# A change to a kernel

A Trainium2 kernel in Tile. Each change is traced through the code before it is run; then its result is given, and at the end why.

## The inputs

From the reference program:

~~~python
D_MODEL = 1024
BATCH = 1
SEQ = 512
DEPTH = 2
HEAD_DIM = 64
N_HEADS = D_MODEL // HEAD_DIM
N_HEADS_A = N_HEADS // 4
N_HEADS_B = N_HEADS // 4
N_HEADS_C = N_HEADS - N_HEADS_A - N_HEADS_B
WIDTH_A = N_HEADS_A * HEAD_DIM
WIDTH_B = N_HEADS_B * HEAD_DIM
WIDTH_C = N_HEADS_C * HEAD_DIM
DIFF_DIM = HEAD_DIM // 2
ROPE_THETA = 500000.0
ROPE_FRACTION = 4
Q_BLOCK = 128
MOBA_BLOCK = 256
MOBA_TOPK = 3
MOBA_Q_CHUNK = 32
DILATED_PATTERNS = ((128, 1), (512, 4), (2048, 16))
SW_BLOCK = 128
D_FF = ((8 * D_MODEL // 3 + 255) // 256) * 256
CONV_WIDTH = 3
EPS = 1e-6
NEG_INF = -1e30
kernel_name = 'hybrid_diff_moba_dilated_block'
_drawn_inputs = setup_inputs
def setup_inputs(seed: int = 0) -> dict:
    key = jax.random.key(seed)
    ks = jax.random.split(key, 16)
    nrm = jax.random.normal
    return {
        'x': nrm(ks[0], (BATCH, SEQ, D_MODEL), jnp.float32),
        'positions': jnp.broadcast_to(jnp.arange(SEQ, dtype=jnp.int32)[None, :], (BATCH, SEQ)),
        'g_mix': 1.0 + 0.02 * nrm(ks[1], (DEPTH, D_MODEL), jnp.float32),
        'w_in': nrm(ks[2], (DEPTH, D_MODEL, 3 * D_MODEL), jnp.float32) * D_MODEL ** -0.5,
        'w_out': nrm(ks[3], (DEPTH, D_MODEL, D_MODEL), jnp.float32) * D_MODEL ** -0.5,
        'lambda_q1': 0.1 * nrm(ks[4], (DEPTH, DIFF_DIM), jnp.float32),
        'lambda_k1': 0.1 * nrm(ks[5], (DEPTH, DIFF_DIM), jnp.float32),
        'lambda_q2': 0.1 * nrm(ks[6], (DEPTH, DIFF_DIM), jnp.float32),
        'lambda_k2': 0.1 * nrm(ks[7], (DEPTH, DIFF_DIM), jnp.float32),
        'g_diff': 1.0 + 0.02 * nrm(ks[8], (DEPTH, HEAD_DIM), jnp.float32),
        'g_ffn': 1.0 + 0.02 * nrm(ks[9], (DEPTH, D_MODEL), jnp.float32),
        'w_up': nrm(ks[10], (DEPTH, D_MODEL, 2 * D_FF), jnp.float32) * D_MODEL ** -0.5,
        'conv_w': nrm(ks[11], (DEPTH, CONV_WIDTH, 2 * D_FF), jnp.float32) * CONV_WIDTH ** -0.5,
        'conv_b': 0.01 * nrm(ks[12], (DEPTH, 2 * D_FF), jnp.float32),
        'w_down': nrm(ks[13], (DEPTH, D_FF, D_MODEL), jnp.float32) * D_FF ** -0.5,
        'g_final': 1.0 + 0.02 * nrm(ks[14], (D_MODEL,), jnp.float32),
    }
def setup_inputs(seed=0):
    import zlib
    import numpy as np
    out = dict(_drawn_inputs(seed))
    spreads = {}
    factors = {'g_mix': 2.684,
     'lambda_q2': 6.561,
     'g_diff': 4.505,
     'g_ffn': 2.777,
     'conv_b': 5.673,
     'g_final': 2.871}
    for name, (base, spread) in spreads.items():
        noise = np.random.default_rng([zlib.crc32(name.encode()), seed]).standard_normal(out[name].shape)
        drawn = base * np.exp(spread * noise) if base else spread * noise
        out[name] = __import__('jax').numpy.asarray(drawn.astype(out[name].dtype))
    for name, factor in factors.items():
        out[name] = (out[name] * factor).astype(out[name].dtype)
    return out
~~~

## The kernel

This version passes the check below. Parts that the changes do not touch are left out, as marked.

~~~python
import math
from collections import deque
from contextlib import ExitStack
import numpy as np
import concourse.bass as bass
import concourse.tile as tile
from concourse import mybir
from concourse._compat import with_exitstack
F = mybir.dt.float32
FR = mybir.dt.float32r
I32 = mybir.dt.int32
AF = mybir.ActivationFunctionType
OP = mybir.AluOpType
S, D, DEPTH, DFF = 512, 1024, 2, 2816
NT = S // 128
KD = D // 128
NF = DFF // 128
HALF = NF // 2
EPS = 1e-6
THETA = 500000.0
NEG = -1e30
SC64 = 64.0 ** -0.5
SC32 = 32.0 ** -0.5
MAGIC = 1.5 * 2.0 ** 23
PI_IN = 3.1415925
RAW_BUFS, HL_BUFS, PAGES, QUADS = 3, 4, 23, 10
def _two_pi_parts():
    c1 = 6.25
    c2 = 34.0 / 1024.0
    rest = 2.0 * math.pi - c1 - c2
    e = math.floor(math.log2(abs(rest)))
    c3 = round(rest * 2.0 ** (4 - e)) * 2.0 ** (e - 4)
    return c1, c2, c3, rest - c3
def _inv_freq(rot):
    half = rot // 2
    j = np.arange(half, dtype=np.float32) * np.float32(2.0) / np.float32(rot)
    return np.power(np.float32(THETA), -j).astype(np.float32)
# ... lines 38 to 48 left out
def kernel_body(
# ... lines 50 to 65 left out
    w_down: bass.AP,
    g_final: bass.AP,
    rope_c: bass.AP,
    out: bass.AP,
):
    nc = tc.nc
    V, A, G, T = nc.vector, nc.scalar, nc.gpsimd, nc.tensor
    const = ctx.enter_context(tc.tile_pool(name="const", bufs=1))
    sb = ctx.enter_context(tc.tile_pool(name="sb", bufs=1))
    pp = ctx.enter_context(tc.tile_pool(name="pp", bufs=1, space=bass.MemoryType.PSUM))
    ctx.enter_context(tc.manual_schedule())
    def page(name, dtype=F, shape=(128, 512)):
        return sb.tile(list(shape), dtype, name=name, tag="pg", bufs=PAGES)
    def quad(name, dtype=FR):
        return sb.tile([128, 4, 512], dtype, name=name, tag="quad", bufs=QUADS)
    def bank(name, dtype=F, shape=(128, 512)):
        return pp.tile(list(shape), dtype, name=name, tag="ps", bufs=8)
    def stat(name, n=8):
        return sb.tile([128, 8], F, name=name, tag="stat", bufs=24)[:, :n]
    units = []
    def add_tok(w, l, rows, pieces):
        for r in rows:
            units.append(("t", w, l, r, pieces))
    def add_feat(w, l, c0):
        units.append(("f", w, l, c0, None))
    KTILES = [(0, 2), (2, 2), (4, 2), (6, 2)]
    DOWN = [[(0, 2), (2, 2), (4, 2), (6, 2), (8, 2), (10, 1)],
# ... lines 93 to 117 left out
    def emit_dma():
        u = n_dma[0]
        if u >= len(units):
            return
        n_dma[0] += 1
        kind, w, l, a, pieces = units[u]
        if kind == "t":
            k0, n = a
            raw = sb.tile([128, 2, 512], F, name="raw", tag="raw", bufs=RAW_BUFS)
            o = 0
            for c0, nc_ in pieces:
                nc.sync.dma_start(
                    out=raw[:, 0:n, o:o + nc_],
                    in_=w[l, k0 * 128:(k0 + n) * 128, c0:c0 + nc_].rearrange("(k p) c -> p k c", p=128))
                o += nc_
        else:
            raw = sb.tile([128, KD, 128], F, name="raw", tag="raw", bufs=RAW_BUFS)
            nc.sync.dma_start(out=raw, in_=w[l, :, a:a + 128].rearrange("(k p) c -> p k c", p=128))
        raws[u] = raw
    def emit_split():
        u = n_split[0]
        if u >= len(units):
            return
        while n_dma[0] <= u:
            emit_dma()
        n_split[0] += 1
        raw = raws.pop(u)
        kind, _, _, a, _ = units[u]
        shape = [128, 2, 512] if kind == "t" else [128, KD, 128]
        hi = sb.tile(shape, FR, name="whi", tag="whi", bufs=HL_BUFS)
        lo = sb.tile(shape, FR, name="wlo", tag="wlo", bufs=HL_BUFS)
        n = a[1] if kind == "t" else KD
        A.copy(hi[:, 0:n], raw[:, 0:n])
        V.tensor_tensor(out=lo[:, 0:n], in0=raw[:, 0:n], in1=hi[:, 0:n], op=OP.subtract)
        his[u], los[u] = hi, lo
        emit_dma()
    def use(n=1, ahead=2):
        u0 = n_used[0]
        n_used[0] += n
        while n_split[0] < min(len(units), u0 + max(n, 1 + ahead)):
            emit_split()
        return [(his.pop(u), los.pop(u)) for u in range(u0, u0 + n)]
    now, credit, ratio = [0.0], [0.0], [0.0]
# ... lines 161 to 163 left out
        def __init__(self, cost, fn, deps=()):
            self.cost, self.fn, self.deps, self.done = cost, fn, deps, None
        def ready(self, force):
            for s, lat in self.deps:
                if s.done is None or (not force and now[0] < s.done + lat):
                    return False
            return True
    def push(kind, cost, fn, deps=()):
        s = Step(cost, fn, tuple(deps))
        queues[kind].append(s)
        return s
    def run_one(force=False):
        for f in ([False, True] if force else [False]):
            for q in queues.values():
# ... lines 178 to 184 left out
        return False
    def tick(us):
        now[0] += us
        credit[0] = min(credit[0] + us * ratio[0], 2.0)
        while credit[0] > 0 and run_one():
            pass
    def drain(step):
        while step.done is None:
            assert run_one(True)
    X = [[const.tile([128, 512], F, name=f"x{t}_{c}") for c in range(2)] for t in range(NT)]
    def load_x(t):
        for c in range(2):
            nc.sync.dma_start(out=X[t][c], in_=x[0, t * 128:(t + 1) * 128, c * 512:(c + 1) * 512])
    gbc = {}
    def load_g(key, src):
        g = [page("gbc") for _ in range(2)]
        for c in range(2):
            s = src[c * 512:(c + 1) * 512]
            nc.sync.dma_start(out=g[c], in_=bass.AP(tensor=s.tensor, offset=s.offset, ap=[[0, 128], [1, 512]]))
        gbc[key] = g
    load_x(0)
    load_g(("mix", 0), g_mix[0])
    emit_dma()
    load_x(1)
    emit_dma()
    load_x(2)
    emit_dma()
    load_x(3)
    emit_dma()
    jp = const.tile([128, 128], I32, name="jp")
    G.iota(jp, pattern=[[1, 128]], base=0, channel_multiplier=-1)
    ident = const.tile([128, 128], F, name="ident")
    V.tensor_scalar(out=ident, in0=jp, scalar1=0.0, scalar2=None, op0=OP.is_equal)
    identr = const.tile([128, 128], FR, name="identr")
    V.tensor_copy(identr, ident)
    eps_t = const.tile([128, 1], F, name="eps_t")
    V.memset(eps_t, EPS)
    halfpi = const.tile([128, 1], F, name="halfpi")
    V.memset(halfpi, math.pi / 2)
    c_pos_t = const.tile([128, NT], I32, name="c_pos_t")
    nc.gpsimd.dma_start(out=c_pos_t, in_=positions[0].rearrange("(t p) -> p t", p=128))
    ropec = const.tile([128, 4], F, name="ropec")
    nc.gpsimd.dma_start(out=ropec, in_=rope_c)
    lam_in = const.tile([128, 4, DEPTH * 32], F, name="lam_in")
    for i, s in enumerate((lambda_q1, lambda_k1, lambda_q2, lambda_k2)):
        nc.gpsimd.dma_start(out=lam_in[:, i, :],
                            in_=bass.AP(tensor=s.tensor, offset=s.offset, ap=[[0, 128], [1, DEPTH * 32]]))
    gd = const.tile([128, DEPTH], F, name="gd")
    for l in range(DEPTH):
        for h in range(2):
            nc.gpsimd.dma_start(out=gd[64 * h:64 * h + 64, l:l + 1],
                                in_=g_diff[l:l + 1, :].rearrange("a p -> p a"))
    CP = _two_pi_parts()
    def sincos(ang, k, r, sin, cos, sign):
        V.tensor_scalar(out=k, in0=ang, scalar1=1.0 / (2.0 * math.pi), scalar2=MAGIC, op0=OP.mult, op1=OP.add)
        V.tensor_scalar(out=k, in0=k, scalar1=MAGIC, scalar2=None, op0=OP.subtract)
        src = ang
        for c in CP:
            V.scalar_tensor_tensor(out=r, in0=k, scalar=-c, in1=src, op0=OP.mult, op1=OP.add)
            src = r
        V.tensor_scalar(out=r, in0=r, scalar1=PI_IN, scalar2=-PI_IN, op0=OP.min, op1=OP.max)
        A.activation(sin, r, AF.Sin, scale=sign)
        V.scalar_tensor_tensor(out=k, in0=r, scalar=-1.0, in1=r, op0=OP.mult, op1=OP.max)
        A.activation(cos, k, AF.Sin, scale=-1.0, bias=halfpi)
    cc_t = const.tile([128, NT, 8], F, name="cc_t")
    sn_t = const.tile([128, NT, 8], F, name="sn_t")
    def rope_tokens():
        inv = _inv_freq(8)
        pos = stat("pos_t", NT)
        V.tensor_copy(pos, c_pos_t)
        ang = const.tile([128, NT, 4], F, name="ang_t")
        k = const.tile([128, NT, 4], F, name="k_t")
        r = const.tile([128, NT, 4], F, name="r_t")
        for j in range(4):
            V.tensor_scalar(out=ang[:, :, j], in0=pos, scalar1=float(inv[j]), scalar2=None, op0=OP.mult)
        sincos(ang, k, r, sn_t[:, :, 4:8], cc_t[:, :, 0:4], 1.0)
        V.tensor_copy(cc_t[:, :, 4:8], cc_t[:, :, 0:4])
        V.tensor_scalar(out=sn_t[:, :, 0:4], in0=sn_t[:, :, 4:8], scalar1=-1.0, scalar2=None, op0=OP.mult)
    cos_f = const.tile([128, 512], F, name="cos_f")
    sin_f = const.tile([128, 512], F, name="sin_f")
    def rope_features():
        pi = page("pos_i", I32)
        s = positions[0]
        nc.gpsimd.dma_start(out=pi, in_=bass.AP(tensor=s.tensor, offset=s.offset, ap=[[0, 128], [1, 512]]))
        ang, k, r = page("ang"), page("k"), page("r")
        V.tensor_copy(k, pi)
        V.tensor_scalar(out=ang, in0=k, scalar1=ropec[:, 0:1], scalar2=None, op0=OP.mult)
        sincos(ang, k, r, sin_f, cos_f, ropec[:, 1:2])
        V.tensor_scalar(out=sin_f, in0=sin_f, scalar1=ropec[:, 2:3], scalar2=None, op0=OP.mult)
        V.tensor_scalar(out=cos_f, in0=cos_f, scalar1=ropec[:, 2:3], scalar2=ropec[:, 3:4],
                        op0=OP.mult, op1=OP.add)
    m_causal = const.tile([128, 512], F, name="m_causal")
    m_dilated = const.tile([128, 512], F, name="m_dilated")
    dist = page("dist", I32)
    G.iota(dist, pattern=[[-1, 512]], base=384, channel_multiplier=1)
    def causal_mask():
        V.tensor_scalar(out=m_causal, in0=dist, scalar1=0.0, scalar2=NEG, op0=OP.is_lt, op1=OP.mult)
    def dilated_mask():
        d, c, w = page("d", I32), page("c"), page("w")
        V.tensor_scalar(out=c, in0=dist, scalar1=128.0, scalar2=None, op0=OP.is_le)
        for m in (3, 15):
            V.tensor_scalar(out=d, in0=dist, scalar1=m, scalar2=None, op0=OP.bitwise_and)
            V.tensor_scalar(out=w, in0=d, scalar1=0.0, scalar2=None, op0=OP.is_equal)
            V.tensor_tensor(out=c, in0=c, in1=w, op=OP.add)
        V.tensor_scalar(out=w, in0=dist, scalar1=0.0, scalar2=None, op0=OP.is_ge)
        V.tensor_tensor(out=c, in0=c, in1=w, op=OP.mult)
        V.tensor_scalar(out=m_dilated, in0=c, scalar1=0.0, scalar2=NEG, op0=OP.is_equal, op1=OP.mult)
        for n in (2, 3):
            V.tensor_scalar(out=w, in0=c, scalar1=float(n), scalar2=math.log(n) / SC64,
                            op0=OP.is_equal, op1=OP.mult)
            V.tensor_tensor(out=m_dilated, in0=m_dilated, in1=w, op=OP.add)
    nlam = const.tile([128, DEPTH], F, name="nlam")
    def lambdas():
        e = stat("lam_e", 4)
        scr = page("lam_scr")
        for l in range(DEPTH):
            sl = slice(32 * l, 32 * l + 32)
            for i in range(2):
                V.tensor_tensor_reduce(out=scr[:, 0:32], in0=lam_in[:, 2 * i, sl], in1=lam_in[:, 2 * i + 1, sl],
                                       op0=OP.mult, op1=OP.add, scale=1.0, scalar=0.0,
                                       accum_out=e[:, 2 * l + i:2 * l + i + 1])
        A.activation(e, e, AF.Exp)
        for l in range(DEPTH):
            lam_init = 0.8 - 0.6 * math.exp(-0.3 * l)
            V.tensor_tensor(out=nlam[:, l:l + 1], in0=e[:, 2 * l + 1:2 * l + 2], in1=e[:, 2 * l:2 * l + 1],
                            op=OP.subtract)
            V.tensor_scalar(out=nlam[:, l:l + 1], in0=nlam[:, l:l + 1], scalar1=-lam_init, scalar2=None, op0=OP.add)
            V.tensor_scalar(out=gd[:, l:l + 1], in0=gd[:, l:l + 1], scalar1=1.0 - lam_init, scalar2=None, op0=OP.mult)
    bones = const.tile([128, 128], F, name="bones")
# ... lines 314 to 316 left out
    convs = {}
    def load_conv(l):
        n = 2 * NF
        r1 = page("cv1", F, (128, 128))
        r2 = page("cv2", F, (128, 128))
        cw = conv_w[l].rearrange("w (f p) -> (w f) p", p=128)
        cb = conv_b[l].rearrange("(f p) -> f p", p=128)
        nc.gpsimd.dma_start(out=r1, in_=cw[0:128, :])
        nc.gpsimd.dma_start(out=r2[0:3 * n - 128, :], in_=cw[128:3 * n, :])
        nc.gpsimd.dma_start(out=r2[3 * n - 128:4 * n - 128, :], in_=cb)
        convs[l] = (r1, r2)
    def make_conv(l):
        r1, r2 = convs[l]
        m = 8 * NF - 128
        b = bank("cvp")
        T.transpose(b[:, 0:128], r1, ident)
        T.transpose(b[:, 128:128 + m], r2[0:m, :], ident[0:m, 0:m])
        t = sb.tile([128, 8 * NF], F, name="conv", tag="conv", bufs=1)
        A.copy(t, b[:, 0:8 * NF])
        convs[l] = t
    ssum = {}
    def square(t, c):
        if t not in ssum:
            ssum[t] = stat("ss", 2)
        scr = page("sqs")
        A.activation(scr, X[t][c], AF.Square, accum_out=ssum[t][:, c:c + 1])
    def rstd_of(t):
        ss = ssum.pop(t)
        r = stat("rstd", 4)
        V.tensor_scalar(out=r[:, 0:1], in0=ss[:, 0:1], scalar1=ss[:, 1:2], scalar2=1.0 / D, op0=OP.add, op1=OP.mult)
        A.activation(r[:, 1:2], r[:, 0:1], AF.Ln, bias=eps_t)
        A.activation(r[:, 1:2], r[:, 1:2], AF.Exp, scale=-0.5)
        y = r[:, 1:2]
        V.scalar_tensor_tensor(out=r[:, 2:3], in0=r[:, 0:1], scalar=EPS, in1=y, op0=OP.add, op1=OP.mult)
        V.tensor_scalar(out=r[:, 2:3], in0=r[:, 2:3], scalar1=y, scalar2=-0.5, op0=OP.mult, op1=OP.mult)
        V.tensor_scalar(out=r[:, 3:4], in0=r[:, 2:3], scalar1=1.5, scalar2=y, op0=OP.add, op1=OP.mult)
        return r[:, 3:4]
    hn = {}
    def norm(t, key):
        r = rstd_of(t)
        hn[t] = [page("hn") for _ in range(2)]
        for c in range(2):
            V.scalar_tensor_tensor(out=hn[t][c], in0=X[t][c], scalar=r, in1=gbc[key][c], op0=OP.mult, op1=OP.mult)
    hT = {}
    def new_hT():
        hT["hi"] = [quad("hTh") for _ in range(2)]
        hT["lo"] = [quad("hTl") for _ in range(2)]
    def hT_of(t):
        h = hn.pop(t)
        for c in range(2):
            b = bank("htp", F, (128, 4, 128))
            for k in range(4):
                T.transpose(b[:, k, :], h[c][:, 128 * k:128 * k + 128], ident)
            hi = hT["hi"][c][:, :, 128 * t:128 * t + 128]
            lo = hT["lo"][c][:, :, 128 * t:128 * t + 128]
            A.copy(hi, b)
            V.tensor_tensor(out=lo, in0=b, in1=hi, op=OP.subtract)
        now[0] += 0.9
    def three(o, ah, al, bh, bl, first, last):
        T.matmul(o, lhsT=ah, rhs=bh, start=first, stop=False)
        T.matmul(o, lhsT=ah, rhs=bl, start=False, stop=False)
        T.matmul(o, lhsT=al, rhs=bh, start=False, stop=last)
    def tok_mm(o, act, t, wts, ks, first, last):
        n = sum(len(k) for k in ks)
        i = 0
        for (wh, wl), kk in zip(wts, ks):
            for j, k in enumerate(kk):
                ah, al = act(k)
                sl = slice(128 * t, 128 * t + 128)
                three(o, ah[:, sl], al[:, sl], wh[:, j, :], wl[:, j, :], first and i == 0, last and i == n - 1)
                i += 1
        return n * 0.65
    def act_h(k):
        return hT["hi"][k // 4][:, k % 4, :], hT["lo"][k // 4][:, k % 4, :]
    def tok_group(name, evac, joint_first=False, hooks=None):
        banks = [bank(name) for _ in range(NT)]
        if joint_first:
            wts = use(4, 0)
            for t in range(NT):
                if hooks:
                    hooks(t)
                us = tok_mm(banks[t], act_h, t, wts, [(0, 1), (2, 3), (4, 5), (6, 7)], True, True)
                evac(t, banks[t])
                tick(us)
            return
        for i in range(4):
            wts = use()
            for t in range(NT):
                us = tok_mm(banks[t], act_h, t, wts, [(2 * i, 2 * i + 1)], i == 0, i == 3)
                if i == 3:
                    evac(t, banks[t])
                tick(us)
    def feat_group(name, halves=None):
        b = bank(name)
        (wh, wl), = use()
        for k in range(KD):
            ah, al = act_h(k)
            three_f(b, wh[:, k, :], wl[:, k, :], ah, al, k == 0, k == KD - 1)
            if k % 2:
                tick(1.3)
        return b
    def three_f(o, wh, wl, ah, al, first, last):
        T.matmul(o, lhsT=wh, rhs=ah, start=first, stop=False)
        T.matmul(o, lhsT=wh, rhs=al, start=False, stop=False)
        T.matmul(o, lhsT=wl, rhs=ah, start=False, stop=last)
    def add_x(t, c, b):
        V.tensor_tensor(out=X[t][c], in0=b, in1=X[t][c], op=OP.add)
    att = {}
    def start_attention(l):
        att.clear()
        att.update(l=l, last_v={}, fin={}, order=[])
    def qk_rope_tokens(t, b):
# ... lines 429 to 435 left out
        V.tensor_tensor(out=r[:, :, 0:4], in0=yv[:, :, 4:8], in1=sn_t[:, t, None, 0:4].to_broadcast([128, 16, 4]),
                        op=OP.mult)
        V.tensor_tensor(out=r[:, :, 4:8], in0=yv[:, :, 0:4], in1=sn_t[:, t, None, 4:8].to_broadcast([128, 16, 4]),
                        op=OP.mult)
        V.tensor_tensor(out=yv[:, :, 0:8], in0=yv[:, :, 0:8], in1=cc, op=OP.mult)
        V.tensor_tensor(out=yv[:, :, 0:8], in0=yv[:, :, 0:8], in1=r, op=OP.add)
        tiles = []
        for qk in range(2):
            w = sb.tile([128, 8, 128], FR, name="qkst", tag="qkst", bufs=2)
# ... lines 445 to 462 left out
    def rope_feature(b, name):
        sh, y = page("sh"), page("yf")
        V.stream_shuffle(out=sh, in_=b, mask=[(i + 8) % 16 if i < 16 else i for i in range(32)])
        V.tensor_tensor(out=y, in0=b, in1=cos_f, op=OP.mult)
        G.tensor_tensor(out=sh, in0=sh, in1=sin_f, op=OP.mult)
        V.tensor_tensor(out=y, in0=y, in1=sh, op=OP.add)
        hi, lo = page(name + "h", FR), page(name + "l", FR)
        A.copy(hi, y)
        V.tensor_tensor(out=lo, in0=y, in1=hi, op=OP.subtract)
        return hi, lo
    def softmax(ps, dst, i, mask, sc, acc):
        n = 128 * (i + 1)
        V.tensor_tensor_reduce(out=dst, in0=ps, in1=mask[:, 512 - n:512], op0=OP.add, op1=OP.min,
                               scale=-sc, scalar=3e38, accum_out=acc[0])
        A.activation(dst, dst, AF.Exp, scale=-1.0, bias=acc[0], accum_out=acc[1])
    def p_views(x3, x20, x1):
        return {3: x3, 2: x20[:, 0:384], 0: x20[:, 384:512], 1: x1}
    def add_pair(kind, pr, mixq, slot, vsrc, qk=None, mask=None, vdep=()):
        st = {}
        l = att["l"]
        order = att["order"]
        def score(i):
# ... lines 485 to 544 left out
        def value(j):
            if j == 0:
                st["o"] = bank("pv")
            for h in range(2):
                T.matmul(st["o"][64 * h:64 * h + 64, 128 * j:512], lhsT=vsrc(j, h), rhs=st["pt"][h, j],
                         start=j == 0, stop=j == NT - 1)
        def finish():
            o = st["o"]
            if slot == 0:
                att[mixq] = (quad("mixh"), quad("mixl"))
            mh, ml = att[mixq]
            A.copy(mh[:, slot, :], o)
            V.tensor_tensor(out=ml[:, slot, :], in0=o, in1=mh[:, slot, :], op=OP.subtract)
        def finish_diff0():
            sq = page("osq")
            A.activation(sq, st["o"], AF.Square)
            st["sq"] = sq
        def finish_diff1():
            o = st["o"]
            if slot == 0:
                att[mixq] = (quad("mixh"), quad("mixl"))
            mh, ml = att[mixq]
            v = bank("ov")
            T.matmul(v, lhsT=bones, rhs=st["sq"], start=True, stop=True)
            y, a = st["sq"], page("oa")
            A.activation(y, v, AF.Ln, bias=eps_t)
            A.activation(y, y, AF.Exp, scale=-0.5)
            V.scalar_tensor_tensor(out=a, in0=v, scalar=EPS, in1=y, op0=OP.add, op1=OP.mult)
            V.tensor_tensor(out=a, in0=a, in1=y, op=OP.mult)
            V.tensor_scalar(out=a, in0=a, scalar1=-0.5, scalar2=1.5, op0=OP.mult, op1=OP.add)
            V.tensor_tensor(out=a, in0=a, in1=y, op=OP.mult)
            V.scalar_tensor_tensor(out=a, in0=o, scalar=gd[:, l:l + 1], in1=a, op0=OP.mult, op1=OP.mult)
            A.copy(mh[:, slot, :], a)
            V.tensor_tensor(out=ml[:, slot, :], in0=a, in1=mh[:, slot, :], op=OP.subtract)
# ... lines 579 to 607 left out
    def mixer(l, first):
        start_attention(l)
        last = {}
        def ev_qk(t, b):
            if t:
                last["e"]()
                now[0] += 1.0
            last["e"] = qk_rope_tokens(t, b)
        def pre(t):
            if first:
                hT_of(t)
                if t + 2 < NT and t + 2 in ssum:
                    pass
        ratio[0] = 0.0
        tok_group("qka", ev_qk, True, norm_hooks[0])
        e = push("E", 1.0, last["e"])
        e.cost, now[0] = 1.0, now[0]
        att["avail"] = [(e, 1.5)]
        ratio[0] = 0.5
        vab = quad("vab", F)
        vc = quad("vc", F)
        got_v = Step(0.0, None)
        for pr in range(2):
            add_pair("A", pr, "mixab", pr, lambda j, h, pr=pr: vab[:, j, 128 * pr + 64 * h:128 * pr + 64 * h + 64],
                     vdep=[(got_v, 1.5)])
        att["avail"] = []
        for f in later:
            f()
        later.clear()
        tok_group("vab", lambda t, b: A.copy(vab[:, t, :], b))
        got_v.done = now[0]
        tok_group("vc", lambda t, b: A.copy(vc[:, t, :], b))
        ratio[0] = 0.7
        for p in range(6):
# ... lines 642 to 645 left out
            if p < 2:
                add_pair("B", p, "mixab", 2 + p,
                         lambda j, h, p=p: vab[:, j, 256 + 128 * p + 64 * h:256 + 128 * p + 64 * h + 64],
                         q + k, m_causal)
            else:
                add_pair("C", p - 2, "mixc", p - 2,
                         lambda j, h, p=p: vc[:, j, 128 * (p - 2) + 64 * h:128 * (p - 2) + 64 * h + 64],
                         q + k, m_dilated)
        load_g(("ffn", l), g_ffn[l])
        def act_m(k):
            mh, ml = att["mixab" if k < 4 else "mixc"]
            return mh[:, k % 4, :], ml[:, k % 4, :]
        for k in range(4):
            drain(att["fin"]["mixab", k])
        for c in range(2):
            banks = [bank("op") for _ in range(NT)]
            for i in range(2):
                wts = use()
                for t in range(NT):
                    us = tok_mm(banks[t], act_m, t, wts, [(2 * i, 2 * i + 1)], i == 0, i == 1)
                    if i == 1:
                        add_x(t, c, banks[t])
                    tick(us)
        for k in range(2):
            drain(att["fin"]["mixc", k])
        for c in range(2):
            banks = [bank("op") for _ in range(NT)]
            wts = use()
            for t in range(NT):
                us = tok_mm(banks[t], act_m, t, wts, [(4, 5)], True, True)
                add_x(t, c, banks[t])
                tick(us)
        for k in range(2, 4):
            drain(att["fin"]["mixc", k])
        wts = use(2)
        new_hT()
        for t in range(NT):
            for c in range(2):
                b = bank("op")
                us = tok_mm(b, act_m, t, wts[c:c + 1], [(6, 7)], True, True)
                add_x(t, c, b)
                square(t, c)
                now[0] += us
            norm(t, ("ffn", l))
            if t >= 2:
                hT_of(t - 2)
    def mlp(l, nxt):
        cv = convs[l]
        keep = {}
        def conv(b, f, name):
            u = page(name)
            A.activation(u, b, AF.Identity, scale=cv[:, 88 + f:89 + f], bias=cv[:, 132 + f:133 + f])
            V.scalar_tensor_tensor(out=u[:, 1:512], in0=b[:, 0:511], scalar=cv[:, 44 + f:45 + f], in1=u[:, 1:512],
                                   op0=OP.mult, op1=OP.add)
            V.scalar_tensor_tensor(out=u[:, 2:512], in0=b[:, 0:510], scalar=cv[:, f:f + 1], in1=u[:, 2:512],
                                   op0=OP.mult, op1=OP.add)
            return u
        for h in range(2):
            gh = [quad("gh") for _ in range(3)]
            gl = [quad("gl") for _ in range(3)]
            for p in range(HALF):
                f = HALF * h + p
                if h == 0 and p == 0:
                    wts = use(2, 2)
                    bs = [bank("up") for _ in range(2)]
                    for s in range(2):
                        for g in range(2):
                            wh, wl = wts[g]
                            for k in range(KD):
                                ah, al = act_h(k)
                                sl = slice(256 * s, 256 * s + 256)
                                three_f(bs[g][:, sl], wh[:, k, :], wl[:, k, :], ah[:, sl], al[:, sl],
                                        k == 0, k == KD - 1)
                            now[0] += 2.6
                            if s == 0:
                                hT_of(2 + g)
                    bg, bv = bs
                else:
                    bg = feat_group("upg")
                    bv = feat_group("upv")
                cg = conv(bg, f, "cg")
                A.activation(cg, cg, AF.Silu)
                cvl = conv(bv, NF + f, "cv")
                V.tensor_tensor(out=cvl, in0=cg, in1=cvl, op=OP.mult)
                A.copy(gh[p // 4][:, p % 4, :], cvl)
                V.tensor_tensor(out=gl[p // 4][:, p % 4, :], in0=cvl, in1=gh[p // 4][:, p % 4, :], op=OP.subtract)
            def act_g(k):
                return gh[k // 4][:, k % 4, :], gl[k // 4][:, k % 4, :]
            for c in range(2):
                banks = [bank("dn") for _ in range(NT)]
                rows = DOWN[c]
                end = h == 1 and c == 1
                m = len(rows) - 2 if end else len(rows)
                for i in range(m):
                    wts = use()
                    k0, n = rows[i]
                    for t in range(NT):
                        us = tok_mm(banks[t], act_g, t, wts, [tuple(range(k0, k0 + n))], i == 0, i == len(rows) - 1)
                        if i == len(rows) - 1:
                            add_x(t, c, banks[t])
                            if h == 1:
                                square(t, c)
                        now[0] += us
                if end:
                    wts = use(2)
                    ks = [tuple(range(k0, k0 + n)) for k0, n in rows[m:]]
                    if nxt is not None:
                        new_hT()
                    for t in range(NT):
                        us = tok_mm(banks[t], act_g, t, wts, ks, False, True)
                        add_x(t, c, banks[t])
                        square(t, c)
                        now[0] += us
                        if nxt is not None:
                            norm(t, nxt)
                            if t >= 2:
                                hT_of(t - 2)
                        else:
                            final(t)
                elif h == 1 and c == 0:
                    if nxt is not None:
                        load_g(nxt, g_mix[l + 1])
                    else:
                        load_g("final", g_final)
    def final(t):
        r = rstd_of(t)
        for c in range(2):
            o = page("o")
            V.scalar_tensor_tensor(out=o, in0=X[t][c], scalar=r, in1=gbc["final"][c], op0=OP.mult, op1=OP.mult)
            nc.sync.dma_start(out=out[0, t * 128:(t + 1) * 128, c * 512:(c + 1) * 512], in_=o)
    def hooks_first(t):
        hT_of(t)
    def hooks_next(t):
        if t in (1, 2):
            hT_of(t + 1)
    norm_hooks = [hooks_first]
    new_hT()
    for t in range(NT):
        for c in range(2):
            square(t, c)
        norm(t, ("mix", 0))
    rope_tokens()
    lambdas()
    causal_mask()
    later = [rope_features, dilated_mask]
    for l in range(DEPTH):
        load_conv(l)
        mixer(l, l == 0)
        make_conv(l)
        mlp(l, ("mix", l + 1) if l + 1 < DEPTH else None)
        norm_hooks[0] = hooks_next
_INS = ["x", "positions", "g_mix", "w_in", "w_out", "lambda_q1", "lambda_k1", "lambda_q2", "lambda_k2",
        "g_diff", "g_ffn", "w_up", "conv_w", "conv_b", "w_down", "g_final"]
def build(arrays):
    import concourse.bacc as bacc
    nc = bacc.Bacc("TRN2", target_bir_lowering=False, num_devices=1)
    args = [nc.dram_tensor(n, a.shape, mybir.dt.from_np(a.dtype), kind="ExternalInput").ap()
            for n, a in arrays.items()]
    args.append(nc.dram_tensor("out_0_dram", (1, S, D), F, kind="ExternalOutput").ap())
    with tile.TileContext(nc) as tc:
        kernel_body(tc, *args)
    return nc
# ... lines 808 to 815 left out
~~~

## The check

Each version is built for the chip and then run in the instruction-level simulator with its race detector on. The run must end, and the outputs must be finite and agree with the reference within bounds. A version can fail by a data race, a semaphore race, a deadlock, NaN or inf, wrong values, a read of memory that it has not written, or a refusal by the build. The simulator fills memory that was never written with NaN and refuses most reads of bytes that still belong to an earlier tile. Tile gives a tile its slot at its first write; tiles of one tag take their slots in the order in which the code first writes them, while other ready work may be reordered; a deadlock over slots is found when the kernel is built.

## Change 1, to the kernel above

~~~diff
--- before.py
+++ after.py
@@ -23,7 +23,8 @@
 SC32 = 32.0 ** -0.5
 MAGIC = 1.5 * 2.0 ** 23
 PI_IN = 3.1415925
-RAW_BUFS, HL_BUFS, PAGES, QUADS = 3, 4, 23, 10
+RAW_BUFS, HL_BUFS, PAGES, NORM_PAGES, QUADS, SIDE_BANKS = 3, 4, 17, 6, 10, 4
+PRIO = 300
 def _two_pi_parts():
     c1 = 6.25
     c2 = 34.0 / 1024.0
@@ -69,19 +70,54 @@
     out: bass.AP,
 ):
     nc = tc.nc
-    V, A, G, T = nc.vector, nc.scalar, nc.gpsimd, nc.tensor
+    in_order = [False]
+    class Ordered:
+        def __init__(self, engine):
+            self.engine = engine
+        def __getattr__(self, name):
+            f = getattr(self.engine, name)
+            def call(*a, **k):
+                i = f(*a, **k)
+                if in_order[0]:
+                    tc.keep_in_program_order(i)
+                return i
+            return call
+    V, A, G, T = Ordered(nc.vector), Ordered(nc.scalar), Ordered(nc.gpsimd), Ordered(nc.tensor)
     const = ctx.enter_context(tc.tile_pool(name="const", bufs=1))
     sb = ctx.enter_context(tc.tile_pool(name="sb", bufs=1))
     pp = ctx.enter_context(tc.tile_pool(name="pp", bufs=1, space=bass.MemoryType.PSUM))
-    ctx.enter_context(tc.manual_schedule())
+    NORM = {"gbc", "hn", "o", "ya", "ra", "sh", "yf"}
     def page(name, dtype=F, shape=(128, 512)):
-        return sb.tile(list(shape), dtype, name=name, tag="pg", bufs=PAGES)
+        norm = name in NORM
+        return sb.tile(list(shape), dtype, name=name, tag="pg" if norm else "ap",
+                       bufs=NORM_PAGES if norm else PAGES)
     def quad(name, dtype=FR):
         return sb.tile([128, 4, 512], dtype, name=name, tag="quad", bufs=QUADS)
+    SIDE = {"sc", "ptp", "pv", "ov", "stk", "htp", "cvp", "upv"}
     def bank(name, dtype=F, shape=(128, 512)):
-        return pp.tile(list(shape), dtype, name=name, tag="ps", bufs=8)
+        side = name in SIDE
+        return pp.tile(list(shape), dtype, name=name, tag="side" if side else "main",
+                       bufs=SIDE_BANKS if side else 8 - SIDE_BANKS)
     def stat(name, n=8):
         return sb.tile([128, 8], F, name=name, tag="stat", bufs=24)[:, :n]
+    tables = {"load": None, "ops": []}
+    def behind(ins, prev):
+        tc.add_manual_dep(ins.ins, prev.ins.name,
+                          mybir.DependencyInfo(mybir.DependencyClass.NoSync, mybir.DependencyReason.DATA),
+                          reason="one table set at a time")
+    def table_set(name):
+        p = A.preload_act_table_set(name)
+        for i in tables["ops"]:
+            behind(p, i)
+        if tables["load"] is not None:
+            behind(p, tables["load"])
+        tables.update(load=p, ops=[])
+    def act(out, in_, func, **kw):
+        i = A.activation(out, in_, func, **kw)
+        behind(i, tables["load"])
+        tables["ops"].append(i)
+    LN_EXP = "natural_log_exp_and_others"
+    SILU = "silu_and_others"
     units = []
     def add_tok(w, l, rows, pieces):
         for r in rows:
@@ -147,8 +183,9 @@
         hi = sb.tile(shape, FR, name="whi", tag="whi", bufs=HL_BUFS)
         lo = sb.tile(shape, FR, name="wlo", tag="wlo", bufs=HL_BUFS)
         n = a[1] if kind == "t" else KD
-        A.copy(hi[:, 0:n], raw[:, 0:n])
-        V.tensor_tensor(out=lo[:, 0:n], in0=raw[:, 0:n], in1=hi[:, 0:n], op=OP.subtract)
+        with tc.high_priority(PRIO if u > 3 else 0):
+            A.copy(hi[:, 0:n], raw[:, 0:n])
+            V.tensor_tensor(out=lo[:, 0:n], in0=raw[:, 0:n], in1=hi[:, 0:n], op=OP.subtract)
         his[u], los[u] = hi, lo
         emit_dma()
     def use(n=1, ahead=2):
@@ -202,15 +239,15 @@
             s = src[c * 512:(c + 1) * 512]
             nc.sync.dma_start(out=g[c], in_=bass.AP(tensor=s.tensor, offset=s.offset, ap=[[0, 128], [1, 512]]))
         gbc[key] = g
+    c_pos_t = const.tile([128, NT], I32, name="c_pos_t")
+    nc.gpsimd.dma_start(out=c_pos_t, in_=positions[0].rearrange("(t p) -> p t", p=128))
     load_x(0)
+    emit_dma()
     load_g(("mix", 0), g_mix[0])
-    emit_dma()
-    load_x(1)
-    emit_dma()
-    load_x(2)
-    emit_dma()
-    load_x(3)
-    emit_dma()
+    for t in range(1, NT):
+        load_x(t)
+        if t < RAW_BUFS:
+            emit_dma()
     jp = const.tile([128, 128], I32, name="jp")
     G.iota(jp, pattern=[[1, 128]], base=0, channel_multiplier=-1)
     ident = const.tile([128, 128], F, name="ident")
@@ -221,8 +258,6 @@
     V.memset(eps_t, EPS)
     halfpi = const.tile([128, 1], F, name="halfpi")
     V.memset(halfpi, math.pi / 2)
-    c_pos_t = const.tile([128, NT], I32, name="c_pos_t")
-    nc.gpsimd.dma_start(out=c_pos_t, in_=positions[0].rearrange("(t p) -> p t", p=128))
     ropec = const.tile([128, 4], F, name="ropec")
     nc.gpsimd.dma_start(out=ropec, in_=rope_c)
     lam_in = const.tile([128, 4, DEPTH * 32], F, name="lam_in")
@@ -243,9 +278,9 @@
             V.scalar_tensor_tensor(out=r, in0=k, scalar=-c, in1=src, op0=OP.mult, op1=OP.add)
             src = r
         V.tensor_scalar(out=r, in0=r, scalar1=PI_IN, scalar2=-PI_IN, op0=OP.min, op1=OP.max)
-        A.activation(sin, r, AF.Sin, scale=sign)
+        act(sin, r, AF.Sin, scale=sign)
         V.scalar_tensor_tensor(out=k, in0=r, scalar=-1.0, in1=r, op0=OP.mult, op1=OP.max)
-        A.activation(cos, k, AF.Sin, scale=-1.0, bias=halfpi)
+        act(cos, k, AF.Sin, scale=-1.0, bias=halfpi)
     cc_t = const.tile([128, NT, 8], F, name="cc_t")
     sn_t = const.tile([128, NT, 8], F, name="sn_t")
     def rope_tokens():
@@ -303,7 +338,7 @@
                 V.tensor_tensor_reduce(out=scr[:, 0:32], in0=lam_in[:, 2 * i, sl], in1=lam_in[:, 2 * i + 1, sl],
                                        op0=OP.mult, op1=OP.add, scale=1.0, scalar=0.0,
                                        accum_out=e[:, 2 * l + i:2 * l + i + 1])
-        A.activation(e, e, AF.Exp)
+        act(e, e, AF.Exp)
         for l in range(DEPTH):
             lam_init = 0.8 - 0.6 * math.exp(-0.3 * l)
             V.tensor_tensor(out=nlam[:, l:l + 1], in0=e[:, 2 * l + 1:2 * l + 2], in1=e[:, 2 * l:2 * l + 1],
@@ -317,8 +352,7 @@
     convs = {}
     def load_conv(l):
         n = 2 * NF
-        r1 = page("cv1", F, (128, 128))
-        r2 = page("cv2", F, (128, 128))
+        r1, r2 = (page("cvr", F, (128, 128)) for _ in range(2))
         cw = conv_w[l].rearrange("w (f p) -> (w f) p", p=128)
         cb = conv_b[l].rearrange("(f p) -> f p", p=128)
         nc.gpsimd.dma_start(out=r1, in_=cw[0:128, :])
@@ -334,27 +368,26 @@
         t = sb.tile([128, 8 * NF], F, name="conv", tag="conv", bufs=1)
         A.copy(t, b[:, 0:8 * NF])
         convs[l] = t
-    ssum = {}
+    ssum, hn = {}, {}
     def square(t, c):
         if t not in ssum:
             ssum[t] = stat("ss", 2)
-        scr = page("sqs")
-        A.activation(scr, X[t][c], AF.Square, accum_out=ssum[t][:, c:c + 1])
+            hn[t] = []
+        hn[t].append(page("hn"))
+        A.activation(hn[t][c], X[t][c], AF.Square, accum_out=ssum[t][:, c:c + 1])
     def rstd_of(t):
         ss = ssum.pop(t)
         r = stat("rstd", 4)
         V.tensor_scalar(out=r[:, 0:1], in0=ss[:, 0:1], scalar1=ss[:, 1:2], scalar2=1.0 / D, op0=OP.add, op1=OP.mult)
-        A.activation(r[:, 1:2], r[:, 0:1], AF.Ln, bias=eps_t)
-        A.activation(r[:, 1:2], r[:, 1:2], AF.Exp, scale=-0.5)
+        act(r[:, 1:2], r[:, 0:1], AF.Ln, bias=eps_t)
+        act(r[:, 1:2], r[:, 1:2], AF.Exp, scale=-0.5)
         y = r[:, 1:2]
         V.scalar_tensor_tensor(out=r[:, 2:3], in0=r[:, 0:1], scalar=EPS, in1=y, op0=OP.add, op1=OP.mult)
         V.tensor_scalar(out=r[:, 2:3], in0=r[:, 2:3], scalar1=y, scalar2=-0.5, op0=OP.mult, op1=OP.mult)
         V.tensor_scalar(out=r[:, 3:4], in0=r[:, 2:3], scalar1=1.5, scalar2=y, op0=OP.add, op1=OP.mult)
         return r[:, 3:4]
-    hn = {}
     def norm(t, key):
         r = rstd_of(t)
-        hn[t] = [page("hn") for _ in range(2)]
         for c in range(2):
             V.scalar_tensor_tensor(out=hn[t][c], in0=X[t][c], scalar=r, in1=gbc[key][c], op0=OP.mult, op1=OP.mult)
     hT = {}
@@ -395,7 +428,11 @@
             for t in range(NT):
                 if hooks:
                     hooks(t)
-                us = tok_mm(banks[t], act_h, t, wts, [(0, 1), (2, 3), (4, 5), (6, 7)], True, True)
+                us = 0.0
+                for i in range(4):
+                    us += tok_mm(banks[t], act_h, t, wts[i:i + 1], [(2 * i, 2 * i + 1)], i == 0, i == 3)
+                    if t == NT - 1 and i < 3:
+                        emit_split()
                 evac(t, banks[t])
                 tick(us)
             return
@@ -474,7 +511,7 @@
         n = 128 * (i + 1)
         V.tensor_tensor_reduce(out=dst, in0=ps, in1=mask[:, 512 - n:512], op0=OP.add, op1=OP.min,
                                scale=-sc, scalar=3e38, accum_out=acc[0])
-        A.activation(dst, dst, AF.Exp, scale=-1.0, bias=acc[0], accum_out=acc[1])
+        act(dst, dst, AF.Exp, scale=-1.0, bias=acc[0], accum_out=acc[1])
     def p_views(x3, x20, x1):
         return {3: x3, 2: x20[:, 0:384], 0: x20[:, 384:512], 1: x1}
     def add_pair(kind, pr, mixq, slot, vsrc, qk=None, mask=None, vdep=()):
@@ -567,8 +604,8 @@
             v = bank("ov")
             T.matmul(v, lhsT=bones, rhs=st["sq"], start=True, stop=True)
             y, a = st["sq"], page("oa")
-            A.activation(y, v, AF.Ln, bias=eps_t)
-            A.activation(y, y, AF.Exp, scale=-0.5)
+            act(y, v, AF.Ln, bias=eps_t)
+            act(y, y, AF.Exp, scale=-0.5)
             V.scalar_tensor_tensor(out=a, in0=v, scalar=EPS, in1=y, op0=OP.add, op1=OP.mult)
             V.tensor_tensor(out=a, in0=a, in1=y, op=OP.mult)
             V.tensor_scalar(out=a, in0=a, scalar1=-0.5, scalar2=1.5, op0=OP.mult, op1=OP.add)
@@ -613,27 +650,32 @@
                 last["e"]()
                 now[0] += 1.0
             last["e"] = qk_rope_tokens(t, b)
-        def pre(t):
-            if first:
-                hT_of(t)
-                if t + 2 < NT and t + 2 in ssum:
-                    pass
         ratio[0] = 0.0
-        tok_group("qka", ev_qk, True, norm_hooks[0])
+        if first:
+            in_order[0] = True
+            first_group(ev_qk)
+            lambdas()
+            causal_mask()
+            in_order[0] = False
+            table_set(SILU)
+            rope_features()
+            table_set(LN_EXP)
+            dilated_mask()
+        else:
+            tok_group("qka", ev_qk, True, hooks_next)
         e = push("E", 1.0, last["e"])
         e.cost, now[0] = 1.0, now[0]
         att["avail"] = [(e, 1.5)]
         ratio[0] = 0.5
         vab = quad("vab", F)
         vc = quad("vc", F)
+        for v in (vab, vc):
+            G.memset(v[:, 0, 0:1], 0.0)
         got_v = Step(0.0, None)
         for pr in range(2):
             add_pair("A", pr, "mixab", pr, lambda j, h, pr=pr: vab[:, j, 128 * pr + 64 * h:128 * pr + 64 * h + 64],
                      vdep=[(got_v, 1.5)])
         att["avail"] = []
-        for f in later:
-            f()
-        later.clear()
         tok_group("vab", lambda t, b: A.copy(vab[:, t, :], b))
         got_v.done = now[0]
         tok_group("vc", lambda t, b: A.copy(vc[:, t, :], b))
@@ -652,6 +694,7 @@
                          lambda j, h, p=p: vc[:, j, 128 * (p - 2) + 64 * h:128 * (p - 2) + 64 * h + 64],
                          q + k, m_dilated)
         load_g(("ffn", l), g_ffn[l])
+        load_conv(l)
         def act_m(k):
             mh, ml = att["mixab" if k < 4 else "mixc"]
             return mh[:, k % 4, :], ml[:, k % 4, :]
@@ -668,27 +711,27 @@
                     tick(us)
         for k in range(2):
             drain(att["fin"]["mixc", k])
-        for c in range(2):
-            banks = [bank("op") for _ in range(NT)]
-            wts = use()
-            for t in range(NT):
-                us = tok_mm(banks[t], act_m, t, wts, [(4, 5)], True, True)
-                add_x(t, c, banks[t])
-                tick(us)
-        for k in range(2, 4):
-            drain(att["fin"]["mixc", k])
         wts = use(2)
         new_hT()
-        for t in range(NT):
-            for c in range(2):
-                b = bank("op")
-                us = tok_mm(b, act_m, t, wts[c:c + 1], [(6, 7)], True, True)
-                add_x(t, c, b)
-                square(t, c)
-                now[0] += us
-            norm(t, ("ffn", l))
-            if t >= 2:
-                hT_of(t - 2)
+        for t0 in (0, 2):
+            banks = {(t, c): bank("op") for t in (t0, t0 + 1) for c in range(2)}
+            for t in (t0, t0 + 1):
+                for c in range(2):
+                    us = tok_mm(banks[t, c], act_m, t, wts[c:c + 1], [(4, 5)], True, False)
+                    tick(us)
+            if t0 == 0:
+                for k in range(2, 4):
+                    drain(att["fin"]["mixc", k])
+                wts += use(2, 0)
+            for t in (t0, t0 + 1):
+                for c in range(2):
+                    us = tok_mm(banks[t, c], act_m, t, wts[2 + c:3 + c], [(6, 7)], False, True)
+                    add_x(t, c, banks[t, c])
+                    square(t, c)
+                    now[0] += us
+                norm(t, ("ffn", l))
+                if t >= 2:
+                    hT_of(t - 2)
     def mlp(l, nxt):
         cv = convs[l]
         keep = {}
@@ -706,25 +749,29 @@
             for p in range(HALF):
                 f = HALF * h + p
                 if h == 0 and p == 0:
-                    wts = use(2, 2)
-                    bs = [bank("up") for _ in range(2)]
-                    for s in range(2):
-                        for g in range(2):
+                    wts = use(4, 0)
+                    bs = [bank("up") for _ in range(4)]
+                    for i in range(2):
+                        for g in range(4):
                             wh, wl = wts[g]
                             for k in range(KD):
                                 ah, al = act_h(k)
-                                sl = slice(256 * s, 256 * s + 256)
+                                sl = slice(256 * i, 256 * i + 256)
                                 three_f(bs[g][:, sl], wh[:, k, :], wl[:, k, :], ah[:, sl], al[:, sl],
                                         k == 0, k == KD - 1)
                             now[0] += 2.6
-                            if s == 0:
-                                hT_of(2 + g)
-                    bg, bv = bs
+                            if i == 0 and g in (1, 3):
+                                hT_of(2 + g // 2)
+                            if i == 1:
+                                emit_split()
+                    table_set(SILU)
+                if h == 0 and p < 2:
+                    bg, bv = bs[2 * p:2 * p + 2]
                 else:
                     bg = feat_group("upg")
                     bv = feat_group("upv")
                 cg = conv(bg, f, "cg")
-                A.activation(cg, cg, AF.Silu)
+                act(cg, cg, AF.Silu)
                 cvl = conv(bv, NF + f, "cv")
                 V.tensor_tensor(out=cvl, in0=cg, in1=cvl, op=OP.mult)
                 A.copy(gh[p // 4][:, p % 4, :], cvl)
@@ -735,7 +782,7 @@
                 banks = [bank("dn") for _ in range(NT)]
                 rows = DOWN[c]
                 end = h == 1 and c == 1
-                m = len(rows) - 2 if end else len(rows)
+                m = len(rows) - 3 if end else len(rows)
                 for i in range(m):
                     wts = use()
                     k0, n = rows[i]
@@ -747,7 +794,7 @@
                                 square(t, c)
                         now[0] += us
                 if end:
-                    wts = use(2)
+                    wts = use(3)
                     ks = [tuple(range(k0, k0 + n)) for k0, n in rows[m:]]
                     if nxt is not None:
                         new_hT()
@@ -763,6 +810,7 @@
                         else:
                             final(t)
                 elif h == 1 and c == 0:
+                    table_set(LN_EXP)
                     if nxt is not None:
                         load_g(nxt, g_mix[l + 1])
                     else:
@@ -770,30 +818,48 @@
     def final(t):
         r = rstd_of(t)
         for c in range(2):
-            o = page("o")
+            o = hn[t][c]
             V.scalar_tensor_tensor(out=o, in0=X[t][c], scalar=r, in1=gbc["final"][c], op0=OP.mult, op1=OP.mult)
             nc.sync.dma_start(out=out[0, t * 128:(t + 1) * 128, c * 512:(c + 1) * 512], in_=o)
-    def hooks_first(t):
-        hT_of(t)
     def hooks_next(t):
-        if t in (1, 2):
-            hT_of(t + 1)
-    norm_hooks = [hooks_first]
+        if t == 2:
+            hT_of(3)
+    table_set(LN_EXP)
     new_hT()
-    for t in range(NT):
-        for c in range(2):
-            square(t, c)
-        norm(t, ("mix", 0))
-    rope_tokens()
-    lambdas()
-    causal_mask()
-    later = [rope_features, dilated_mask]
+    first_banks = [bank("qka") for _ in range(NT)]
+    def first_group(evac):
+        wts = {}
+        def mm(t, i):
+            us = tok_mm(first_banks[t], act_h, t, wts[i], [(2 * i, 2 * i + 1)], i == 0, i == 3)
+            if i == 3:
+                evac(t, first_banks[t])
+            now[0] += us
+        def squares(n):
+            for c in range(2):
+                square(n, c)
+        squares(0)
+        norm(0, ("mix", 0))
+        for n in range(NT):
+            if n + 1 < NT:
+                squares(n + 1)
+            wts[n] = use(1, 0)
+            hT_of(n)
+            if n + 1 < NT:
+                norm(n + 1, ("mix", 0))
+            else:
+                table_set(SILU)
+                rope_tokens()
+                table_set(LN_EXP)
+            for i in range(n):
+                mm(n, i)
+                if n == NT - 1:
+                    emit_split()
+            for t in range(n + 1):
+                mm(t, n)
     for l in range(DEPTH):
-        load_conv(l)
         mixer(l, l == 0)
         make_conv(l)
         mlp(l, ("mix", l + 1) if l + 1 < DEPTH else None)
-        norm_hooks[0] = hooks_next
 _INS = ["x", "positions", "g_mix", "w_in", "w_out", "lambda_q1", "lambda_k1", "lambda_q2", "lambda_k2",
         "g_diff", "g_ffn", "w_up", "conv_w", "conv_b", "w_down", "g_final"]
 def build(arrays):
~~~

### Trace

1. The hunks, in order.
- Constants: `PAGES` 23 becomes 17 plus `NORM_PAGES` 6; `SIDE_BANKS` 4; `PRIO` 300.
- `Ordered` wrappers; `manual_schedule` removed; pages split into tags "pg" (6) and "ap" (17); banks into "side" (4) and "main" (4); `table_set`, `act`.
- `emit_split`: priority only.
- Start-up: `c_pos_t` DMA earlier, three `emit_dma` calls.
- `sincos`, `lambdas`, `rstd_of`, `softmax`, `finish_diff1`, and the Silu in `mlp`: `act` replaces `A.activation`.
- `load_conv`: pages named "cvr", tag "ap".
- `square` writes into "hn" pages; `norm` overwrites them.
- `tok_group` joint path: `emit_split` inside t = 3.
- `mixer`: `first_group`, memsets of `vab`, `vc`, `load_conv` moved, out-projection tail regrouped.
- `mlp`: four "up" banks, `use(4, 0)`, tail of three units, `table_set`.
- `final` reuses `hn[t][c]`; `hooks_next` keeps only t == 2; `first_group` is new.

2. Space. SBUF pages: 17 + 6 = 23, as before. PSUM: 4 + 4 = 8 banks. Both totals are unchanged.

3. `hn` bookkeeping in `mlp` at h = 1. In c = 0, `square(t, 0)` runs for t = 0..3, since `if h == 1: square(t, c)` sits under `i == len(rows) - 1`. Each call now allocates a "hn" page, giving four live pages. Then `load_g(nxt, ...)` takes two "gbc" pages of the same tag "pg". That makes 4 + 2 = 6 = `NORM_PAGES`. The ffn "gbc" and the mixer's hn pages are released by then (`hT_of(2)` and `hT_of(3)` run at p = 0).

4. The tail at h = 1, c = 1, t = 0. `square(0, 1)` does `hn[t].append(page("hn"))`, the seventh "pg" page. Does any of the six release before it is written?
- `hn[0][0]`: next access is `norm(0)`, which needs `rstd_of(0)`, which reads `ss[:, 1:2]`. That column is the `accum_out` of `square(0, 1)` itself.
- `hn[1..3][0]`: each is written again in `norm(t)`, which needs `square(t, 1)`. That writes a later tile of tag "pg", and tiles of one tag are first written in code order, so it comes after `square(0, 1)`.
- `gbc[nxt]`: read by `norm(0..3)`, all behind the same squares.

Could reordering delay the six? They are first written before the seventh in code order, so all six hold slots when the seventh asks. In the passing code `square` used a scratch page `sqs` that released at once, and hn was allocated only in `norm`. With 6 slots and 6 holders that all wait on the seventh page, the cycle is closed for l = 0. For l = 1 the same count holds with `gbc["final"]` and `final(t)`.

5. Earlier "pg" use, in `first_group`. `gbc` mix takes 2, `squares(0)` 2, `squares(1)` 2, total 6. `hT_of(0)` needs only `norm(0)` and a side bank, so `hn[0]` releases and `squares(2)` gets slots. At n = 3 no `norm` remains, so `gbc` is free for "ya" and "ra" in the evacuation. This part fits in 6.

6. Mixer tail "pg". `gbc` ffn 2, then `hn[0]` 2 and `hn[1]` 2 make 6. `square(2, 0)` is seventh. `hT_of(0)` is written later in the code, but it needs only `norm(0)`, a side "htp" bank and new quads. `in_order` is False there, so the scheduler may run it first and free two pages. `add_x(2, c)` does not feed it. No cycle shows in the printed lines here. How "sh" and "yf" interleave lies in mixer lines left out.

7. Weight slots, `HL_BUFS` 4. In `first_group`, `wts[0..3]` fill four slots. At n = 3, `mm(3, 0)` is the last reader of unit 0 and `emit_split()` follows it, so unit 4 takes that slot; likewise for i = 1, 2. The readers precede the splits in the code. In `mlp`, i = 1, g finishes unit g before its `emit_split`. `use(3)` and `use(2)` plus `use(2, 0)` stay at or under 4 live units. The order of `units` is built in lines left out; the mixer tail now takes (4,5) for c = 0, 1 then (6,7), the same sequence as before. `use(4, 0)` takes gate, value, gate, value for p = 0, 1, matching `bs[2 * p:2 * p + 2]`.

8. PSUM groups. `mm(t, i)` runs i = 0..3 in rising order for each t: t = 0 at n = 0, 1, 2, 3; t = 2 gets i = 0, 1 at n = 2, then 2, then 3. Start and stop flags are right. In `bs[g]`, the group for columns 0:256 ends at k = 7 before the 256:512 group's start clears the bits; the Trainium skill (PSUM) states that the start clears bits and leaves data, so the first half survives. i = 0 reads hT columns 0:256, tokens 0 and 1; i = 1 follows `hT_of(2)` and `hT_of(3)`.

9. `hT_of` for layer 1. The `mlp` tail does `hT_of(t - 2)` for t = 2, 3, giving tokens 0 and 1. The new `hooks_next` only calls `hT_of(3)` at t == 2. No line calls `hT_of(2)`, while the old hook did at t = 1. So `tok_mm(banks[2], act_h, 2, ...)` in layer 1 reads hT columns 256:384 that this tile never wrote. That is a second fault, an unwritten read, met only at run time in layer 1. It also leaves `hn[2]` unpopped.

10. Remaining items. The memsets write `v[:, 0, 0:1]` in SBUF from GpSimd, legal, and `A.copy(vab[:, 0, :], b)` overwrites them later with a tracked dependency. `rope_tokens` writes `cc_t`, `sn_t` at n = 3 before the first `evac`, which comes at `mm(0, 3)`. Every `act` comes after the first `table_set(LN_EXP)`, so `tables["load"]` is set. `load_conv(l)` still precedes `make_conv(l)`. Whether Sin is in "silu_and_others" the Trainium skill does not say; it lists no such set.

11. Weighing. The slot cycle of step 4 follows from printed lines alone: four `hn[t][0]` pages and two `gbc` pages fill tag "pg", and each is released only after the seventh page is written. It holds on every schedule and is found at build time, ahead of the unwritten hT read of step 9, which needs a run. A builder refusal of one of the new calls could come earlier but is not shown by any line. The forecast is a deadlock over slots at build.

Verdict before the run: it deadlocks (chance of passing: 2 in 100).

### Result

The version deadlocked.

~~~text
DeadlockException: Deadlock detected!
Tile hn_5212 (needed by I-5213, InstActivation from kernel.py::80) is waiting for a slot of tag 'pg' of pool 'sb' (bufs=6); all of that tag's slots are held by gbc_5097, gbc_5098, hn_5073, hn_5080, hn_5087, hn_5094.
Tile whi_5555 (needed by I-5557, InstTensorCopy from kernel.py::80) is waiting for a slot of tag 'whi' (without tag= or offset=, a tile's tag is its name) of pool 'sb' (bufs=4); all of that tag's slots are held by whi_5345, whi_5351, whi_5358, whi_5365.
Tile raw_5559 (needed by I-5560, InstDMACopy from kernel.py::165) is waiting for a slot of tag 'raw' (without tag= or offset=, a tile's tag is its name) of pool 'sb' (bufs=3); all of that tag's slots are held by raw_5355, raw_5362, raw_5369.
If the tiles on a line above must be live at the same time, raise bufs= for their tag or give some of them another tag.
  line 878, in kernel: nc = build(arrays)
  line 871, in build: with tile.TileContext(nc) as tc:
~~~

## Trying a fix

Step 4 found this: hn_5073, hn_5080, hn_5087 and hn_5094 are the four `hn[t][0]`, gbc_5097 and gbc_5098 the next gain, hn_5212 the seventh page. Squaring both halves in the tail lets pages circulate. Step 9's missing `hT_of(2)` is restored too.

~~~diff
--- before.py
+++ after.py
@@ -791,6 +791,4 @@
                         if i == len(rows) - 1:
                             add_x(t, c, banks[t])
-                            if h == 1:
-                                square(t, c)
                         now[0] += us
                 if end:
@@ -802,5 +800,6 @@
                         us = tok_mm(banks[t], act_g, t, wts, ks, False, True)
                         add_x(t, c, banks[t])
-                        square(t, c)
+                        for s in range(2):
+                            square(t, s)
                         now[0] += us
                         if nxt is not None:
@@ -823,6 +822,6 @@
             nc.sync.dma_start(out=out[0, t * 128:(t + 1) * 128, c * 512:(c + 1) * 512], in_=o)
     def hooks_next(t):
-        if t == 2:
-            hT_of(3)
+        if t in (1, 2):
+            hT_of(t + 1)
     table_set(LN_EXP)
     new_hT()
~~~

Two `gbc` pages and two tokens' `hn` pages fill the six slots; `hT_of(0)` then needs no later page and frees two for token 2, as in the mixer tail. `final` frees its pages through the output DMA. Totals stay unchanged. Layer 1 now transposes every token. The remaining risk is a fault hidden beyond the deadlock, such as the table set used for `Sin` or an order in left-out lines; a pass is more likely than not. Chance of passing: 77 in 100.

The patched version passed the check.

The run confirms that the patched version builds and agrees with the reference, though it was not run on a chip. The patch cures both faults and adds no wait for the check's sake. It gives up squaring the `c == 0` halves at the end of the `c == 0` pass: they are now squared in the tail of the `c == 1` pass. The hunk in `hooks_next` was not run alone; `hT_of(2)` could instead stand after the tail's loop, under `nxt is not None`, which was not run either.

## Why change 1 failed

The rule comes from Tile: tiles of a tag are first written in code order, and a slot frees only after its tile's last access. Before the change, `square` wrote a scratch page `sqs` with no later reader, in one tag of 23 slots. For the second fault, a matmul may read only what this tile's writers wrote; the old hook called `hT_of` for tokens 2 and 3.

On a chip. The build stops while the instructions are being ordered, so no program exists and nothing reaches a chip.

The trace in hindsight. Step 4 decided it, and the first line of the message bears it out. The waits for `whi` and `raw` are not separate causes: the patch leaves `HL_BUFS` and `RAW_BUFS` as they were, and the build no longer stops. The failing run stopped at build, so it could not show the unwritten read of step 9; the patched version mends that too, and its pass does not test that hunk alone. The pass settles, for this check, the left-out lines behind steps 6 and 7. On the doubt of step 10 about `Sin` it shows only that the build accepted the table calls and that the outputs stayed within bounds, not that `Sin` is in that set. The earlier refusal of a new call that step 11 left open did not come.

To carry over. When a change turns a scratch tile into a long-lived one or splits a tag into a smaller one, count the tiles of that tag live at the worst point, here between the `c == 0` and `c == 1` passes. Then check whether any holder can release before the next tile of the tag is written. A deadlock at build can hide a fault that shows only when the program runs, so trace the code past the deadlock as well.
